# A change to a kernel

A Trainium2 kernel in raw Bass. Each change is traced through the code before it is run; then its result is given, and at the end why.

## The inputs

From the reference program:

~~~python
D_MODEL = 2048
BATCH = 1
SEQ = 256
DEPTH = 1
CHUNK = 64
EPS = 1e-6
GLA_HEADS = 4
GLA_WIDTH = D_MODEL // 2
GLA_DV = GLA_WIDTH // GLA_HEADS
GLA_DK = GLA_DV // 2
GLA_QK = GLA_HEADS * GLA_DK
GLA_GATE_RANK = 16
GLA_TAU = 16.0
MLSTM_HEADS = 4
MLSTM_WIDTH = D_MODEL - GLA_WIDTH
MLSTM_DV = MLSTM_WIDTH // MLSTM_HEADS
MLSTM_DK = MLSTM_DV // 2
MLSTM_QK = MLSTM_HEADS * MLSTM_DK
CONV_WIDTH = 4
IN_SPLITS = (GLA_QK, GLA_QK, GLA_WIDTH, GLA_WIDTH, GLA_GATE_RANK,
             MLSTM_QK, MLSTM_QK, MLSTM_WIDTH, MLSTM_WIDTH, MLSTM_HEADS, MLSTM_HEADS)
IN_COLS = sum(IN_SPLITS)
PEER_HEADS = 8
N_KEYS = 128
N_EXPERTS = N_KEYS * N_KEYS
PEER_QDIM = 256
PEER_TOPK = 16
PEER_BLOCK = 128
PLE_DIM = 256
kernel_name = "hybrid_gla_mlstm_peer_ple"
_drawn_inputs = setup_inputs
def setup_inputs(seed: int = 0) -> dict:
    key = jax.random.key(seed)
    ks = jax.random.split(key, 24)
    f32 = jnp.float32
    def nrm(k, shape, scale):
        return jax.random.normal(k, shape, f32) * scale
    def gain(k, shape):
        return 1.0 + 0.02 * jax.random.normal(k, shape, f32)
    return {
        "x": nrm(ks[0], (BATCH, SEQ, D_MODEL), 1.0),
        "p": nrm(ks[1], (DEPTH, BATCH, SEQ, PLE_DIM), 1.0),
        "norm_mix": gain(ks[2], (DEPTH, D_MODEL)),
        "w_in": nrm(ks[3], (DEPTH, D_MODEL, IN_COLS), D_MODEL ** -0.5),
        "gla_gate_up": nrm(ks[4], (DEPTH, GLA_GATE_RANK, GLA_QK), GLA_GATE_RANK ** -0.5),
        "gla_gate_bias": nrm(ks[5], (DEPTH, GLA_QK), 0.1),
        "gla_norm": gain(ks[6], (DEPTH, GLA_WIDTH)),
        "mlstm_conv_w": nrm(ks[7], (DEPTH, CONV_WIDTH, 2 * MLSTM_QK), CONV_WIDTH ** -0.5),
        "mlstm_conv_b": nrm(ks[8], (DEPTH, 2 * MLSTM_QK), 0.02),
        "mlstm_igate_bias": nrm(ks[9], (DEPTH, MLSTM_HEADS), 0.1),
        "mlstm_fgate_bias": 3.0 + 3.0 * jax.random.uniform(ks[10], (DEPTH, MLSTM_HEADS), f32),
        "mlstm_norm": gain(ks[11], (DEPTH, MLSTM_WIDTH)),
        "w_out": nrm(ks[12], (DEPTH, GLA_WIDTH + MLSTM_WIDTH, D_MODEL), (GLA_WIDTH + MLSTM_WIDTH) ** -0.5),
        "norm_ffn": gain(ks[13], (DEPTH, D_MODEL)),
        "peer_query": nrm(ks[14], (DEPTH, D_MODEL, PEER_HEADS * PEER_QDIM), D_MODEL ** -0.5),
        "peer_sub_keys": nrm(ks[15], (DEPTH, PEER_HEADS, 2, N_KEYS, PEER_QDIM // 2), (PEER_QDIM // 2) ** -0.5),
        "peer_u": nrm(ks[16], (DEPTH, N_EXPERTS, D_MODEL), D_MODEL ** -0.5),
        "peer_v": nrm(ks[17], (DEPTH, N_EXPERTS, D_MODEL), 0.5),
        "norm_ple": gain(ks[18], (DEPTH, D_MODEL)),
        "w_ple": nrm(ks[19], (DEPTH, PLE_DIM, D_MODEL), PLE_DIM ** -0.5),
        "w_ple_gate": nrm(ks[20], (DEPTH, D_MODEL, D_MODEL), D_MODEL ** -0.5),
        "norm_final": gain(ks[21], (D_MODEL,)),
    }
def setup_inputs(seed=0):
    import zlib
    import numpy as np
    out = dict(_drawn_inputs(seed))
    spreads = {}
    factors = {'gla_norm': 24.06,
     'mlstm_conv_b': 3.103,
     'mlstm_igate_bias': 64.0,
     'mlstm_norm': 26.463,
     'norm_ple': 200.0,
     'norm_final': 21.194,
     'norm_ffn': 9.271}
    for name, (base, spread) in spreads.items():
        noise = np.random.default_rng([zlib.crc32(name.encode()), seed]).standard_normal(out[name].shape)
        drawn = base * np.exp(spread * noise) if base else spread * noise
        out[name] = __import__('jax').numpy.asarray(drawn.astype(out[name].dtype))
    for name, factor in factors.items():
        out[name] = (out[name] * factor).astype(out[name].dtype)
    return out
~~~

## The kernel

This version passes the check below. Parts that the changes do not touch are left out, as marked.

~~~python
from contextlib import ExitStack
import concourse.bass as bass
from concourse import mybir
F32 = mybir.dt.float32
F32R = mybir.dt.float32r
BF16 = mybir.dt.bfloat16
I32 = mybir.dt.int32
U32 = mybir.dt.uint32
U8 = mybir.dt.uint8
ALU = mybir.AluOpType
ACT = mybir.ActivationFunctionType
AXX = mybir.AxisListType.X
P = 128
def build(nc, x, p, norm_mix, w_in, gate_up, gate_bias, gla_norm, conv_w, conv_b, ig_bias, fg_bias,
          mlstm_norm, w_out, norm_ffn, peer_query, sub_keys, peer_u, peer_v, norm_ple, w_ple,
          w_ple_gate, norm_final, out):
    _, S, D = x.shape
    NB = S // P
    KT = D // P
    CW = 512
    NQ = 4
    KQ = KT // NQ
# ... lines 23 to 26 left out
    DV = gla_norm.shape[1] // H
# ... lines 28 to 33 left out
    G = NB * PH
    PLE = p.shape[3]
    LEVELS = P.bit_length() - 1
    DEEP = 4
# ... lines 38 to 44 left out
    ND = D // CW
# ... lines 46 to 50 left out
    with ctx:
# ... lines 52 to 70 left out
        raw = next_to("raw", [P, NQ, KQ, CW], F32)
        off_w = used[0]
        w_hi = next_to("w_hi", [P, 2, KQ, CW], F32R)
# ... lines 74 to 78 left out
        ident = next_to("ident", [P, P], F32)
# ... lines 80 to 83 left out
        zero16 = next_to("zero16", [P, CW], BF16)
        diag = next_to("diag", [P, DEEP, P], F32)
        stat = next_to("stat", [P, 64], F32)
        nwt = next_to("nwt", [P, 8], F32)
# ... lines 88 to 97 left out
        tfp = next_to("tfp", [P, 2, KT // 2, P], F32)
# ... lines 99 to 109 left out
        ones = next_to("ones", [P, 1], F32)
# ... lines 111 to 173 left out
        def pair(name):
            return ctx.enter_context(nc.psum_tensor(name, [P, 2 * CW], F32))
        acc = [pair("acc0"), pair("acc1")]
# ... lines 177 to 183 stand in the diff
        hi_first, hi_done, lo_done, slice_used = sem("hi_first"), sem("hi_done"), sem("lo_done"), sem("slice_used")
        acc_free = [sem(f"acc_free{i}") for i in range(2)]
# ... lines 186 to 191 stand in the diff
        smw_hi, smw_lo, sm_ready, smt_ready = sem("smw_hi"), sem("smw_lo"), sem("sm_ready"), sem("smt_ready")
        abs_ready, softp = sem("abs_ready"), sem("softp")
        diff_ready, decay_ready, qk_ready = sem("diff_ready"), sem("decay_ready"), sem("qk_ready")
# ... lines 195 to 219 left out
        u_free, v_free = sem("u_free"), sem("v_free")
# ... lines 221 to 238 left out
        def mix_of(name):
            if name in ("tG2", "tG3"):
                return acc[int(name[-1]) - 2]
            return mix[M[name] % 2]
        def wait_mix(eng, name):
            eng.wait_ge(mix_ready, M[name] + 1)
        def free_sem(name):
            return mix_free[M[name] % 2]
        def take_mix(pe, name):
            m = M[name]
            if m >= n_before_peer and m < n_before_peer + 2:
                pe.wait_ge(peer_taken, 1)
# ... lines 251 to 265 stand in the diff
        last_rows = [(False, 0), (False, 1), (True, 0), (False, 2), (True, 1), (False, 3), (True, 2), (False, 4),
                     (True, 3), (False, 5), (True, 4), (False, 6), (True, 5), (True, 6), (True, 7), (False, 7)]
        L0 = 11
        PH_NO = {"A": 0, "B": 1, "G": 2}
# ... lines 270 to 274 left out
        def tokens_of(phase):
# ... lines 276 to 282 left out
        def query_slice(c, q):
            if c == ND - 1:
                return (qw_t[:, 0], qw_t[:, 1], qw_x[:, :, :], qw_n[:, :, :])[q]
            return (qw_u, qw_v, raw)[c][:, q, :, :]
        first_set = 1 - M["tQ3"] % 2
        first_q, first_sc = mix[first_set][:, 0:2 * P], mix[first_set][:, CW:CW + 2 * NK]
        def q_bank(hh):
            return (mix[1 - first_set] if hh in (2, 3) else acc[0])[:, (hh % 2) * CW:(hh % 2 + 1) * CW]
        def score_bank(hh):
            return acc[1][:, (hh % 2) * CW:(hh % 2 + 1) * CW]
        def qt_of(hh):
            return qt[:, 2 * (hh % 2):2 * (hh % 2) + 2, :]
# ... lines 295 to 306 stand in the diff
                        for q in range(NQ):
                            sp.wait_ge(lo_done, g * NQ + q - NQ + 1)
                            sp.dma_start(raw[:, q, :, :], quarter[q][:, :, col]).then_inc(raw_in[q], 16)
                    with sp.Fori(0, n) as c:
# ... lines 311 to 320 stand in the diff
                sp.dma_start(wsm[:, :, RANK:NSM], wv[:, :, GATES:GATES + 2 * H]).then_inc(wsm_in, 16)
                sp.dma_start(gup[:, :], gate_up[0]).then_inc(gup_in, 16)
                sp.dma_start(gbias[:, 0:1], ig_bias.rearrange("a h -> h a")).then_inc(gb_in, 16)
                sp.dma_start(gbias[:, 1:2], fg_bias.rearrange("a h -> h a")).then_inc(gb_in, 16)
# ... lines 325 to 331 left out
                def query_load(c, q, done):
                    sp.dma_start(query_slice(c, q), quarters[q][:, :, c * CW:(c + 1) * CW]).then_inc(done, 16)
                stream(w_out[0], gB, 2, 0)
                sp.wait_ge(tlo_done, 8)
# ... lines 336 to 338 left out
                for q in range(NQ):
                    sp.wait_ge(lo_done, (gG - 1) * NQ + q + 1)
                    query_load(2, q, q_in[2])
                sp.wait_ge(slice_used, NQ * gG)
                for q in range(NQ):
                    query_load(1, q, q_in[1])
                sp.wait_ge(keyst_ready, 1)
                for q in range(NQ - 1):
                    query_load(3, q, q_in[3])
                sp.wait_ge(xn2_ready, 1)
                query_load(3, NQ - 1, q_in[3])
                sp.wait_ge(q_ready, PH)
                sp.dma_start(nrow[0:1, :], norm_ffn).then_inc(row_in, 16)
                quarter = slices(w_ple_gate[0])
                for q in range(NQ):
                    if q == NQ // 2:
                        sp.wait_ge(v_in[DEEP - 1], 16 * ((TOPK // DEEP) * (G - 1) + len(pe_picks) // DEEP))
                    sp.wait_ge(q_ready, PH)
                    sp.dma_start(raw[:, q, :, :], quarter[q][:, :, 0:CW]).then_inc(raw_in[q], 16)
                stream(w_ple_gate[0], gG + 1, ND - 1, CW)
                for b in range(NB):
                    sp.wait_ge(out_rest[b], 1)
                    sp.dma_start(out[0, b * P:(b + 1) * P, HALF:], hn[:, b, HALF:]).then_inc(out_done, 16)
                    sp.wait_ge(out_ready[b], 1)
                    sp.dma_start(out[0, b * P:(b + 1) * P, 0:HALF], hn[:, b, 0:HALF]).then_inc(out_done, 16)
                sp.wait_ge(out_done, 16 * 2 * NB)
            @block.gpsimd
            def _(pool):
                nc.gpsimd.memset(ident[:, :], 0.0)
# ... lines 368 to 380 stand in the diff
                                        base=0, pattern=[[1, P]], channel_multiplier=-1)
                nc.gpsimd.affine_select(out=sel[:, :, :], in_=sel[:, :, :], compare_op=ALU.not_equal, fill=1.0,
                                        base=0, pattern=[[-1, H], [0, P]], channel_multiplier=1)
                pool.drain().then_inc(const_ready, 1)
                pool.wait_ge(tlo_done, 8)
# ... lines 386 to 389 left out
                nc.gpsimd.tensor_copy(i16[:, :], ti[:, 0, :]).then_inc(const_ready, 1)
# ... lines 391 to 394 left out
                def step(g, e, up, down, lead=0):
# ... lines 396 to 408 left out
                    for i in range(TOPK + lead):
                        if up and i < TOPK:
                            k = i
                            pool.wait_ge(u_free, g * TOPK + k + 1)
# ... lines 413 to 416 left out
                        if down and i >= lead:
                            k = i - lead
                            pool.wait_ge(v_free, (g - 1) * TOPK + k + 1)
# ... lines 420 to 423 left out
                def row_u(g, e, k):
                    pool.wait_ge(u_free, g * TOPK + k + 1)
# ... lines 426 to 428 left out
                def row_v(g, e, k):
                    pool.wait_ge(v_free, g * TOPK + k + 1)
# ... lines 431 to 484 left out
                for for_pe, j in last_rows:
                    k = (pe_picks if for_pe else dve_picks)[j]
                    if for_pe:
                        pool.wait_ge(v_free, (G - 1) * TOPK + j + 1)
                    elif j < DEEP:
                        pool.wait_ge(u_free, G * TOPK + j + 1)
# ... lines 491 to 500 left out
            def _(act):
                def rms_square(src, junk, phase_no, b):
                    act.activation(junk, src, ACT.Square, accum_out=stat[:, 2 * phase_no + b:2 * phase_no + b + 1]).then_inc(ssq_ready, 1)
                def rms_sqrt(n, lo, hi):
                    act.wait_ge(var_ready, n)
                    act.activation(stat[:, 16 + lo:16 + hi], stat[:, 8 + lo:8 + hi], ACT.Sqrt).then_inc(sqrt_ready, 1)
                def t_hi_part(phase, items=range(4)):
                    no = PH_NO[phase]
                    for i in items:
                        act.wait_ge(tf_ready, 4 * no + i + 1)
                        act.activation(part(tokens_of(phase)[0], phase, i), staged(phase, i), ACT.Copy).then_inc(thi_done, 1)
                def split_hi(s):
                    g, q = s // NQ, s % NQ
                    act.wait_ge(raw_in[q], 16 * (g + 1))
# ... lines 515 to 518 left out
                    act.activation(high_of(s), raw[:, q, :, :], ACT.Copy).then_inc(hi_done, 1)
                def copy_out(g, dst, func):
                    act.wait_ge(slice_used, NQ * (g + 1))
                    for b in range(NB):
                        ins = act.activation(dst[:, b, :], acc_view(g)[:, b, :], func, scale=stat[:, 16 + b:17 + b])
                    ins.then_inc(acc_free[g % 2], 1)
                def acc_view(g):
# ... lines 526 to 532 stand in the diff
                rows(pF, norm_ffn.rearrange("a (k p) -> (a k) p", p=P), KT)
# ... lines 534 to 548 stand in the diff
                        act.wait_ge(abs_ready, n + 1)
                        act.activation(e, e, ACT.Exp, scale=-1.0)
                    act.drain()
                    for e, lnv in pieces:
                        act.activation(lnv, e, ACT.Ln, bias=1.0).then_inc(softp, 1)
                dests = {4: (gv[:, :, 0:CW], ACT.Copy), 5: (gv[:, :, CW:2 * CW], ACT.Copy),
                         6: (mv[:, :, 0:CW], ACT.Copy), 7: (mv[:, :, CW:2 * CW], ACT.Copy),
                         8: (y[:, :, 0:CW], ACT.Silu), 9: (y[:, :, CW:2 * CW], ACT.Silu),
                         10: (y[:, :, W2:W2 + CW], ACT.Sigmoid), 11: (y[:, :, W2 + CW:2 * W2], ACT.Sigmoid)}
                def put_out(g):
                    if g == 4:
                        act.wait_ge(src_ready, NB)
# ... lines 561 to 579 left out
                def head_sqrt(no, col):
                    act.wait_ge(hvar_ready, no)
                    act.activation(stat[:, col:col + 8], stat[:, col:col + 8], ACT.Sqrt).then_inc(hsqrt_ready, 1)
# ... lines 583 to 589 left out
                def act_slot(s):
                    if s == 2:
                        rms_square(h[:, 0, :], y[:, 0, :], 0, 0)
                        act.wait_ge(wsm_in, 32)
                        act.activation(wsm_hl[:, :, 0:NSM], wsm[:, :, :], ACT.Copy).then_inc(smw_hi, 1)
# ... lines 595 to 601 left out
                    if s in (18, 19):
                        act.drain()
                        act.wait_ge(const_ready, 1)
# ... lines 605 to 625 left out
                    if s == 47:
                        t_hi_part("B", (0, 1))
                for g in range(NA):
# ... lines 629 to 634 stand in the diff
                split_hi(NQ * gB)
                put_out(NA - 1)
                split_hi(NQ * gB + 1)
                t_hi_part("B", (2, 3))
# ... lines 639 to 649 left out
                def take_first_query():
                    act.wait_ge(q_first, 1)
                    act.activation(qt_of(0)[:, :, 0:P], first_q.rearrange("p (a t) -> p a t", t=P), ACT.Copy).then_inc(qt_first, 1)
                def take_second_query():
                    act.wait_ge(q_second, 1)
                    act.activation(qt_of(1)[:, :, 0:P], q_bank(1).rearrange("p (a t) -> p a t", t=S)[:, :, 0:P],
                                   ACT.Copy).then_inc(qt_second, 1)
# ... lines 657 to 660 left out
                def take_query(hh):
# ... lines 662 to 664 left out
                    first = P if hh < 2 else 0
                    act.activation(qt_of(hh)[:, :, first:], q_bank(hh).rearrange("p (a t) -> p a t", t=S)[:, :, first:],
                                   ACT.Copy).then_inc(qt_ready, 1)
# ... lines 668 to 676 left out
                def gelu_of(g):
                    act.wait_ge(u_free, DEEP + TOPK * (g + 1))
                    act.activation(act_a[:, :], dots[:, :], ACT.Gelu_apprx_tanh).then_inc(gelu_ready, 1)
                def first_gelu():
                    act.wait_ge(u_free, DEEP + FIRST)
                    act.activation(act_a[:, 0:FIRST], dots[:, 0:FIRST], ACT.Gelu_apprx_tanh).then_inc(gelu_half, 1)
                def other_gelu():
                    act.wait_ge(u_free, DEEP + TOPK)
                    act.activation(act_a[:, FIRST:], dots[:, FIRST:], ACT.Gelu_apprx_tanh).then_inc(gelu_ready, 1)
                def first_diags(picks):
# ... lines 687 to 690 left out
                    for k in picks:
                        act.wait_ge(v_free, k + 1)
                        act.activation(diag[:, k % DEEP, :], ident[:, :], ACT.Copy, scale=wgt[:, k:k + 1]).then_inc(diag_ready, 1)
                def diags(g, picks=range(TOPK)):
                    if picks[0] == 0:
                        act.wait_ge(w_ready, g + 1)
                    for k in picks:
                        act.wait_ge(v_free, g * TOPK + k + 1)
                        act.activation(diag[:, k % DEEP, :], ident[:, :], ACT.Copy, scale=wgt[:, k:k + 1]).then_inc(diag_ready, 1)
                def take_ple(c):
                    wait_mix(act, f"pl{c}")
                    act.activation(ple_tile(c), mix_of(f"pl{c}")[:, :].rearrange("p (b n) -> p b n", b=NB), ACT.Copy).then_inc(free_sem(f"pl{c}"), 1)
# ... lines 703 to 748 left out
                for j, k in enumerate(pe_picks):
# ... lines 750 to 753 left out
                    act.wait_ge(v_free, (G - 1) * TOPK + j + 1)
                    act.activation(diag[:, j % DEEP, :], ident[:, :], ACT.Copy, scale=wgt[:, k:k + 1]).then_inc(diag_ready, 1)
                act.wait_ge(v_free, DEEP + (G - 1) * TOPK + 6)
# ... lines 757 to 768 left out
                for g in range(gG, gG + ND):
                    for q in range(NQ):
                        if g * NQ + q >= NQ * gG + 3:
                            split_hi(g * NQ + q)
                        if (g, q) == (gG, 2):
                            act.wait_ge(h_ready, 2 * NB)
                            act.wait_ge(tlo_done, 12)
# ... lines 776 to 786 left out
                for b in range(NB):
# ... lines 788 to 795 left out
                    act.activation(hn[:, b, HALF:], hn[:, b, HALF:], ACT.Copy, scale=stat[:, 22 + b:23 + b]).then_inc(out_rest[b], 1)
            @block.vector
            def _(dve):
                V = nc.vector
                def rms_scale(n, ssq_count, lo, hi):
                    dve.wait_ge(ssq_ready, ssq_count)
                    v, r, t = stat[:, 8 + lo:8 + hi], stat[:, 16 + lo:16 + hi], nwt[:, 0:hi - lo]
                    V.tensor_scalar(v, stat[:, lo:hi], 1.0 / D, EPS, ALU.mult, ALU.add).then_inc(var_ready, 1)
# ... lines 804 to 816 left out
                def t_scale(phase, gain, i):
                    name = f"t{phase}{i}"
                    dve.drain()
# ... lines 820 to 826 stand in the diff
                    dve.drain().then_inc(w_done, 1)
                def t_lo_part(phase, i):
                    dve.wait_ge(thi_done, 4 * PH_NO[phase] + i + 1)
                    hi, lo = tokens_of(phase)
                    V.tensor_tensor(part(lo, phase, i), staged(phase, i), part(hi, phase, i).bitcast(F32),
                                    ALU.subtract).then_inc(tlo_done, 1)
                def split_lo(s):
                    q = s % NQ
                    dve.wait_ge(hi_done, s + 1)
                    if s >= NQ * gG + 3:
                        dve.wait_ge(slice_used, s - 2)
                    elif 2 <= s < NQ * gG:
# ... lines 839 to 859 stand in the diff
                def small_steps(i):
                    m = mix_of(("sm", "smt", "z")[i])
                    wait_mix(dve, ("sm", "smt", "z")[i])
# ... lines 863 to 905 left out
                def differences(lv):
                    if lv >= 2:
                        dve.wait_ge(mix_ready, M[f"lv{lv - 2}"] + 1)
# ... lines 909 to 920 left out
                def take_level(name, lv):
                    wait_mix(dve, name)
                    if name == f"lv{LEVELS}":
                        V.tensor_copy(stx[:, :, :], mix_of(name)[:, 0:H * P].rearrange("p (h t) -> p h t", t=P)).then_inc(free_sem(name), 1)
                        return
                    V.copy_predicated(st[:, :, :, :].rearrange("p b h t -> p (b h) t"),
                                      mask[:, lv, :].unsqueeze(1).to_broadcast([P, NB * H, P]),
                                      mix_of(name)[:, :].rearrange("p (n t) -> p n t", t=P)).then_inc(free_sem(name), 1)
# ... lines 929 to 955 left out
                def copy_heads(name, dst):
                    b = int(name[-1])
                    wait_mix(dve, name)
                    V.tensor_copy(dst[:, b, :], mix_of(name)[:, :]).then_inc(free_sem(name), 1)
# ... lines 960 to 966 left out
                def token_scales():
                    rms_scale(1, 2, 0, 2)
                    for b in range(NB):
                        V.tensor_scalar(diag[:, b, :], ident[:, :], stat[:, 16 + b:17 + b], None, ALU.mult).then_inc(src_ready, 1)
# ... lines 971 to 976 left out
                def dve_slot(s):
# ... lines 978 to 981 left out
                    if s == 4:
                        wait_mix(dve, "rsb")
                        V.tensor_copy(rs_row, mix_of("rsb")[:, 0:S]).then_inc(free_sem("rsb"), 1)
# ... lines 985 to 1006 left out
                    if s == L0 + 3:
                        wait_mix(dve, "cols")
                        V.tensor_copy(stat[:, 40:56], mix_of("cols")[:, 0:16]).then_inc(free_sem("cols"), 1)
# ... lines 1010 to 1023 left out
                    if s == 35:
# ... lines 1025 to 1027 left out
                        V.scalar_tensor_tensor(sv, mix_of("ps")[:, :], KSC, sv, ALU.mult, ALU.mult).then_inc(free_sem("ps"), 1)
                        wait_mix(dve, "psx")
                        sv = stx2[:, :, :].rearrange("p h t -> p (h t)")
                        V.scalar_tensor_tensor(sv, mix_of("psx")[:, 0:H * P], KSC, sv, ALU.mult, ALU.mult).then_inc(free_sem("psx"), 1)
# ... lines 1032 to 1034 left out
                    if s == 37:
                        dn = small[:, 16:24]
                        wait_mix(dve, "den")
                        V.tensor_copy(dn, mix_of("den")[:, 0:8]).then_inc(free_sem("den"), 1)
# ... lines 1039 to 1110 left out
                cols = slice((ND - 1) * CW, D)
# ... lines 1112 to 1181 left out
                def products(g, b, picks=range(TOPK), select=None):
                    for k in picks:
                        dve.wait_ge(u_in[k % DEEP], 16 * (TOPK // DEEP) * g + 16 * (k // DEEP + 1))
                        V.tensor_tensor_reduce(out=u_ring[:, k % DEEP, :], in0=u_ring[:, k % DEEP, :], in1=xn2[:, b, :],
                                               scale=1.0, scalar=0.0, op0=ALU.mult, op1=ALU.add,
                                               accum_out=dots[:, k:k + 1]).then_inc(u_free, 1)
# ... lines 1188 to 1195 left out
                def first_product(k):
# ... lines 1197 to 1201 left out
                    ins.then_inc(u_free, 1)
# ... lines 1203 to 1214 left out
                dve.wait_ge(const_ready, 2)
# ... lines 1216 to 1250 left out
                def add_half(b, pairs, i):
# ... lines 1252 to 1257 left out
                    dve.drain().then_inc(src_ready, 1)
# ... lines 1259 to 1266 left out
                def normed_last():
                    for i in range(2):
                        cols = slice(i * 2 * CW, (i + 1) * 2 * CW)
# ... lines 1270 to 1292 left out
                V.tensor_copy(pt[:, :, :], mix_of("pt")[:, 0:2 * S].rearrange("p (k t) -> p k t", t=S)).then_inc(free_sem("pt"), 1)
# ... lines 1294 to 1330 left out
                def gain_of(c):
                    cols = slice(c * CW, (c + 1) * CW)
# ... lines 1333 to 1354 left out
                cols = slice((ND - 1) * CW, D)
                for b in range(NB):
# ... lines 1357 to 1369 left out
                    V.tensor_scalar(v, stat[:, 6 + b:7 + b], 1.0 / D, EPS, ALU.mult, ALU.add).then_inc(var_ready, 1)
                    V.tensor_tensor(hn[:, b, cols], h[:, b, cols], nrow[:, cols], ALU.mult)
# ... lines 1372 to 1376 left out
            def _(pe):
                T = nc.tensor
                def transposes(phase, items=range(4)):
# ... lines 1380 to 1390 stand in the diff
                            kt = kh * 8 + k
                            o = mix_of(name)[:, k * P:(k + 1) * P]
                            ins = T.transpose(o, src[:, b, kt * P:(kt + 1) * P], ident[:, :])
                        ins.then_inc(mix_ready, 1)
# ... lines 1395 to 1397 left out
                def token_slice(q, lo_count, blocks=range(NB), ks=range(KQ)):
                    hi, lo = tokens_of("G" if lo_count > NQ * gG else "B")
                    w_high, w_low = high_of(lo_count - 1), low_of(lo_count - 1)
                    into = acc_of((lo_count - 1) // NQ)
                    pe.wait_ge(lo_done, lo_count)
                    for k in ks:
                        kt = q * KQ + k
                        for b in blocks:
                            tok = slice(b * P, (b + 1) * P)
                            for n, (a, w) in enumerate(((hi, w_high), (hi, w_low), (lo, w_high))):
                                ins = T.matmul(into[:, b * CW:(b + 1) * CW], a[:, kt, tok], w[:, k, :],
                                               start=(kt == 0 and n == 0), stop=(kt == KT - 1 and n == 2))
                    if blocks[-1] == NB - 1:
# ... lines 1411 to 1425 stand in the diff
                            kt = q * KQ + k
                            if n == 0 and q == 0 and k == KQ // 2:
                                pe.wait_ge(hi_done, 1)
                            for c in range(CW // P):
                                ins = T.matmul(acc[0][:, c * S:(c + 1) * S], w[:, q, k, c * P:(c + 1) * P], a[:, kt, :],
                                               start=(kt == 0 and n == 0 and c % 2 == 0), stop=False, skip_group_check=True)
                    ins.then_inc(slice_used, 1)
                def column_slice(q, lo_count):
                    if lo_count <= 2:
# ... lines 1435 to 1443 stand in the diff
                            kt = q * KQ + k
                            for c in range(CW // P):
                                ins = T.matmul(acc[set_no][:, c * S:(c + 1) * S], w[:, s_slot, k, c * P:(c + 1) * P], a[:, kt, :],
                                               start=(kt == 0 and n == 0 and c % 2 == 0), stop=(kt == KT - 1 and n == 2),
                                               skip_group_check=True)
                    ins.then_inc(slice_used, 1)
                def out_slice(q, lo_count):
                    w_high, w_low, into = high_of(lo_count - 1), low_of(lo_count - 1), acc_of((lo_count - 1) // NQ)
                    pe.wait_ge(hi_done, lo_count)
                    for n, (a, w) in enumerate(((t_hi, w_high), (t_lo, w_high), (t_hi, w_low))):
                        if n == 1 and lo_count == NQ * gB + 3:
                            pe.wait_ge(tlo_done, 8)
                        if n == 2:
                            pe.wait_ge(lo_done, lo_count)
                        for k in range(KQ):
                            kt = q * KQ + k
                            for b in range(NB):
                                ins = T.matmul(into[:, b * CW:(b + 1) * CW], a[:, kt, b * P:(b + 1) * P], w[:, k, :],
                                               start=(kt == 0 and n == 0), stop=(kt == KT - 1 and n == 2))
                    ins.then_inc(slice_used, 1)
                def chunk(g, kind, after=None):
                    begin_chunk(g % 2, g // 2 if g >= 2 else None)
                    for q in range(NQ):
# ... lines 1467 to 1480 stand in the diff
                        ins = T.matmul(m[0:NSM, 0:S], wsm_hl[:, kt, 0:NSM], t_lo[:, kt, :], start=False, stop=(kt == KT - 1), skip_group_check=True)
                    ins.then_inc(mix_ready, 1)
                def level_item(name, lv):
                    take_mix(pe, name)
                    m = mix_of(name)
# ... lines 1486 to 1499 left out
                    ins.then_inc(mix_ready, 1)
                def attend(name, within, across, values):
                    b = int(name[-1])
                    take_mix(pe, name)
                    for n in range(H):
                        o, cols = mix_of(name)[:, n * DV:(n + 1) * DV], slice(n * DV, (n + 1) * DV)
                        ins = T.matmul(o, within[:, b, n, :], values[:, b, cols], start=True, stop=(b == 0))
                        if b == 1:
                            ins = T.matmul(o, across[:, n, :], values[:, 0, cols], start=False, stop=True)
                    ins.then_inc(mix_ready, 1)
                def pe_slot(s):
                    if s == 0:
# ... lines 1512 to 1520 stand in the diff
                        small_products()
                    if s == 4:
                        take_mix(pe, "smt")
                        pe.wait_ge(sm_ready, 1)
                        m = mix_of("smt")
                        T.matmul(m[0:RANK, 0:S], sm_sum[:, 0:RANK], small_t, start=True, stop=True)
                        T.matmul(m[0:H, S:2 * S], sm_sum[:, RANK:RANK + H], small_t, start=True, stop=True)
                        T.matmul(m[0:H, 2 * S:3 * S], sm_sum[:, RANK + H:NSM], small_t, start=True, stop=True).then_inc(mix_ready, 1)
                    if s == 6:
# ... lines 1530 to 1534 left out
                        ins.then_inc(mix_ready, 1)
                    if s == L0:
                        level_item("lvd", LEVELS)
                    if s == L0 + 1:
# ... lines 1539 to 1544 left out
                        ins.then_inc(mix_ready, 1)
# ... lines 1546 to 1548 left out
                        ins.then_inc(mix_ready, 1)
# ... lines 1550 to 1557 left out
                    if s == 33:
# ... lines 1559 to 1564 left out
                        ins.then_inc(mix_ready, 1)
# ... lines 1566 to 1568 left out
                        ins.then_inc(mix_ready, 1)
                    if s == 35:
# ... lines 1571 to 1578 left out
                        ins.then_inc(mix_ready, 1)
# ... lines 1580 to 1587 left out
                pe.wait_ge(tlo_done, 6)
                def transpose_h(c):
# ... lines 1590 to 1595 left out
                    ins.then_inc(mix_ready, 1)
                def after_b(s):
# ... lines 1598 to 1600 left out
                    if r == 1:
                        pe.wait_ge(thi_done, 8)
                    if r in (5, 9, 13):
                        transpose_h(r // 4 - 1)
                    if r == 7:
                        for i in range(2):
# ... lines 1607 to 1610 left out
                            ins.then_inc(mix_ready, 1)
# ... lines 1612 to 1672 left out
                last_transposes(1).then_inc(mix_ready, 1)
# ... lines 1674 to 1679 left out
                query(1, range(0, KQ), (1,)).then_inc(u_slot_read, 1)
# ... lines 1681 to 1684 left out
                for q in range(NQ):
# ... lines 1686 to 1693 left out
                    query(3, range(KQ * q, KQ * q + KQ)).then_inc(v_slot_read if q < NQ - 1 else q_ready, 1)
# ... lines 1695 to 1816 left out
~~~

## The check

Each version is built for the chip and then run in the instruction-level simulator with its race detector on. The run must end, and the outputs must be finite and agree with the reference within bounds. A version can fail by a data race, a semaphore race, a deadlock, NaN or inf, wrong values, a read of memory that it has not written, or a refusal by the build. The simulator fills memory that was never written with NaN and refuses most reads of bytes that still belong to an earlier tile.

## Change 1, to the kernel above

~~~diff
--- before.py
+++ after.py
@@ -177,7 +177,7 @@
         mix = [pair("mix0"), pair("mix1")]
         def sem(name):
             return ctx.enter_context(nc.semaphore(name))
-        x_in = [sem(f"x_in{b}") for b in range(NB)]
+        x_in = [sem(f"x_in{q}") for q in range(NQ)]
         par_first, par_in, wsm_in, gup_in, gb_in = sem("par_first"), sem("par_in"), sem("wsm_in"), sem("gup_in"), sem("gb_in")
         keys_in, nffn_in, nfin_in, p_in, wple_in = (sem(n) for n in ("keys_in", "nffn_in", "nfin_in", "p_in", "wple_in"))
         raw_in = [sem(f"raw_in{q}") for q in range(NQ)]
@@ -186,6 +186,7 @@
         mix_ready = sem("mix_ready")
         mix_free = [sem(f"mix_free{i}") for i in range(2)]
         const_ready, mask_ready = sem("const_ready"), sem("mask_ready")
+        ident_ready, zero_ready = sem("ident_ready"), sem("zero_ready")
         tf_ready, thi_done, tlo_done = sem("tf_ready"), sem("thi_done"), sem("tlo_done")
         ssq_ready, var_ready, sqrt_ready = sem("ssq_ready"), sem("var_ready"), sem("sqrt_ready")
         src_ready = sem("src_ready")
@@ -251,15 +252,19 @@
             elif m >= 2:
                 pe.wait_ge(mix_free[m % 2], m // 2)
         def item(phase, i):
-            return (i % 2, i // 2) if phase in "AB" else (i // 2, i % 2)
+            return (i % 2, i // 2) if phase == "B" else (i // 2, i % 2)
         small_t = y[0:2 * NSM, 0, 0:S]
         ones_pp, rs_row = stx[:, 0, :], stx[:, 1:3, :].rearrange("p b t -> p (b t)")
         def src_blocks(phase):
             return {"A": h, "B": y, "G": h}[phase]
         def part(t, phase, i):
+            if phase == "A":
+                return t[:, 4 * i:4 * i + 4, :]
             b, kh = item(phase, i)
             return t[:, kh * 8:kh * 8 + 8, b * P:(b + 1) * P]
         def staged(phase, i):
+            if phase == "A":
+                return tfp[:, i % 2, :, :].rearrange("p (k b) t -> p k (b t)", b=NB)
             return t_q[:, 4 * i:4 * i + 4, :] if phase == "Q" else (tfp_gate if phase == "G" else tfp)[:, i % 2, :, :]
         dve_picks = range(1, TOPK, 2)
         pe_picks = range(0, TOPK, 2)
@@ -295,12 +300,11 @@
         with nc.Block() as block:
             @block.sync
             def _(sp):
-                HD = D // 2
-                def tokens_in(kh):
-                    for b in range(NB):
-                        sp.dma_start(h[:, b, kh * HD:(kh + 1) * HD],
-                                     x[0, b * P:(b + 1) * P, kh * HD:(kh + 1) * HD]).then_inc(x_in[b], 16)
-                tokens_in(0)
+                def tokens_in(q, blocks=range(NB)):
+                    cols = slice(q * CW, (q + 1) * CW)
+                    for b in blocks:
+                        sp.dma_start(h[:, b, cols], x[0, b * P:(b + 1) * P, cols]).then_inc(x_in[q], 16)
+                tokens_in(0, (0,))
                 def stream(w, g0, n, col0):
                     quarter = slices(w)
                     def chunk(g, col):
@@ -311,10 +315,10 @@
                         chunk(c + g0, bass.ds(c * CW + col0, CW))
                 quarter = slices(w_in[0])
                 for q in range(NQ):
+                    if q in (1, 2):
+                        tokens_in(q)
                     if q == 2:
-                        for b in range(NB):
-                            sp.wait_ge(x_in[b], 16)
-                        tokens_in(1)
+                        tokens_in(3)
                     sp.dma_start(raw[:, q, :, :], quarter[q][:, :, 0:CW]).then_inc(raw_in[q], 16)
                 wv = w_in[0].rearrange("(k p) n -> p k n", p=P)
                 sp.dma_start(wsm[:, :, 0:RANK], wv[:, :, GLR:GLR + RANK]).then_inc(wsm_in, 16)
@@ -368,13 +372,13 @@
                 pool.drain()
                 nc.gpsimd.affine_select(out=ident[:, :], in_=ident[:, :], compare_op=ALU.not_equal, fill=1.0,
                                         base=0, pattern=[[-1, P]], channel_multiplier=1)
+                pool.drain().then_inc(ident_ready, 1)
                 nc.gpsimd.iota(it_i[:, :], pattern=[[1, P]], base=0, channel_multiplier=0)
                 nc.gpsimd.iota(it_p[:, :], pattern=[[0, P]], base=0, channel_multiplier=1)
                 nc.gpsimd.memset(cbias[:, :], 0.0)
                 nc.gpsimd.memset(sel[:, :, :], 0.0)
                 nc.gpsimd.memset(ones[:, :], 1.0)
                 nc.gpsimd.memset(ones_pp, 1.0)
-                nc.gpsimd.memset(zero16[:, :], 0.0)
                 nc.gpsimd.memset(cin[:, :, 0:CONV - 1], 0.0)
                 pool.drain()
                 nc.gpsimd.affine_select(out=cbias[:, :], in_=cbias[:, :], compare_op=ALU.is_ge, fill=BIG,
@@ -526,7 +530,10 @@
                     return acc_of(g)[:, :].rearrange("p (b n) -> p b n", n=CW)
                 def rows(dst0, vec, n, done=par_in):
                     act.dma_start(stack[dst0:dst0 + n, :], vec).then_inc(done, 16)
+                act.dma_start(h[:, 1, 0:CW], x[0, P:2 * P, 0:CW]).then_inc(x_in[0], 16)
                 rows(pM, norm_mix.rearrange("a (k p) -> (a k) p", p=P), KT, par_first)
+                act.wait_ge(ident_ready, 1)
+                act.activation(nwt[:, 7:8], ident[:, 0:1], ACT.Sqrt)
                 rows(pG, gla_norm.rearrange("a (k p) -> (a k) p", p=P), KT // 2)
                 rows(pG + KT // 2, mlstm_norm.rearrange("a (k p) -> (a k) p", p=P), KT // 2)
                 rows(pP, norm_ple.rearrange("a (k p) -> (a k) p", p=P), KT)
@@ -534,15 +541,11 @@
                 rows(pB, gate_bias.rearrange("a (k p) -> (a k) p", p=P), 4)
                 rows(pC, conv_w.rearrange("a t (k p) -> (a t k) p", p=P), 8 * CONV)
                 rows(pCB, conv_b.rearrange("a (k p) -> (a k) p", p=P), 8)
-                act.wait_ge(const_ready, 1)
-                act.activation(nwt[:, 7:8], ones[:, :], ACT.Sqrt)
                 t_hi_part("A", (0,))
                 act.wait_ge(raw_in[0], 16)
-                act.activation(w_hi[:, 0, 0:KQ // 2, :], raw[:, 0, 0:KQ // 2, :], ACT.Copy).then_inc(hi_first, 1)
-                t_hi_part("A", (1,))
                 act.activation(w_hi[:, 0, KQ // 2:, :], raw[:, 0, KQ // 2:, :], ACT.Copy).then_inc(hi_done, 1)
                 split_hi(1)
-                t_hi_part("A", (2, 3))
+                t_hi_part("A", (1,))
                 def softplus_parts():
                     pieces = ((tfp[:, 0, :, :], tfp[:, 1, :, :]), (rowm[0:H, 2, :], rowm[0:H, 3, :]))
                     for n, (e, _) in enumerate(pieces):
@@ -629,6 +632,8 @@
                     for q in range(NQ):
                         if g * NQ + q >= 2:
                             split_hi(g * NQ + q)
+                        if g * NQ + q == 2:
+                            t_hi_part("A", (2, 3))
                         if q == 1 and g >= 5:
                             put_out(g - 1)
                         act_slot(g * NQ + q)
@@ -820,7 +825,7 @@
                     wait_mix(dve, name)
                     dst = staged(phase, i)
                     n, w = dst.shape[1], dst.shape[2]
-                    first = gain + (4 * i if phase == "Q" else 8 * item(phase, i)[1])
+                    first = gain + (4 * i if phase in "AQ" else 8 * item(phase, i)[1])
                     w_done = tq_ready if phase == "Q" else tf_ready
                     V.tensor_tensor(dst, mix_of(name)[:, :].rearrange("p (k t) -> p k t", t=w),
                                     par[:, first:first + n].unsqueeze(2).to_broadcast([P, n, w]), ALU.mult).then_inc(free_sem(name), 1)
@@ -839,21 +844,25 @@
                         dve.wait_ge(slice_used, s - 1)
                     V.tensor_tensor(low_of(s), raw[:, q, :, :], high_of(s).bitcast(F32),
                                     ALU.subtract).then_inc(lo_done, 1)
-                dve.wait_ge(const_ready, 1)
-                dve.drain().then_inc(u_free, DEEP)
-                dve.drain().then_inc(v_free, DEEP)
+                V.memset(zero16[:, :], 0.0).then_inc(zero_ready, 1)
                 wait_mix(dve, "par")
                 V.tensor_copy(par[:, pM:pM + KT], mix_of("par")[:, 0:KT]).then_inc(free_sem("par"), 1)
                 t_scale("A", pM, 0)
+                dve.wait_ge(raw_in[0], 16)
+                V.tensor_copy(w_hi[:, 0, 0:KQ // 2, :], raw[:, 0, 0:KQ // 2, :]).then_inc(hi_first, 1)
+                t_lo_part("A", 0)
+                dve.drain()
+                split_lo(0)
                 t_scale("A", pM, 1)
-                t_lo_part("A", 0)
                 t_lo_part("A", 1)
-                split_lo(0)
                 split_lo(1)
                 t_scale("A", pM, 2)
                 t_scale("A", pM, 3)
                 t_lo_part("A", 2)
                 t_lo_part("A", 3)
+                dve.wait_ge(const_ready, 1)
+                dve.drain().then_inc(u_free, DEEP)
+                dve.drain().then_inc(v_free, DEEP)
                 wait_mix(dve, "parx")
                 V.tensor_copy(par[:, KT:], mix_of("parx")[:, KT:NPAR]).then_inc(free_sem("parx"), 1)
                 V.tensor_tensor(sm_sum[:, :], ident[0:2 * NSM, 0:NSM], ident[0:2 * NSM, NSM:2 * NSM], ALU.add)
@@ -1380,11 +1389,17 @@
                     src = src_blocks(phase)
                     for i in items:
                         name = f"t{phase}{i}"
+                        if phase == "A":
+                            pe.wait_ge(x_in[i], 16 * NB)
+                            take_mix(pe, name)
+                            for k in range(4):
+                                for b in range(NB):
+                                    ins = T.transpose(mix_of(name)[:, (k * NB + b) * P:(k * NB + b + 1) * P],
+                                                      src[:, b, (4 * i + k) * P:(4 * i + k + 1) * P], ident[:, :])
+                            ins.then_inc(mix_ready, 1)
+                            continue
                         b, kh = item(phase, i)
-                        if phase == "A":
-                            pe.wait_ge(x_in[b], 16 * (kh + 1))
-                        else:
-                            pe.wait_ge(src_ready, {"B": NB + kh, "G": 2 * NB + 2 * b + kh}[phase] + 1)
+                        pe.wait_ge(src_ready, {"B": NB + kh, "G": 2 * NB + 2 * b + kh}[phase] + 1)
                         if name not in ("tG2", "tG3"):
                             take_mix(pe, name)
                         for k in range(8):
@@ -1411,15 +1426,17 @@
                         ins.then_inc(slice_used, 1)
                     return ins
                 def first_column_slice(q):
+                    pe.wait_ge(thi_done, q + 1)
                     if q == 0:
                         pe.wait_ge(hi_first, 1)
                     else:
                         pe.wait_ge(hi_done, q + 1)
                     for n, (w, a) in enumerate(((w_hi, t_hi), (w_hi, t_lo), (w_lo, t_hi))):
-                        if n == 2 and q == 0:
-                            transposes("A", (2, 3))
-                        if n == 1 and q == 0:
-                            pe.wait_ge(tlo_done, 2)
+                        if n == 1:
+                            transposes("A", (q + 1,))
+                            pe.wait_ge(tlo_done, q + 1)
+                        if n == 2 and q == 1:
+                            transposes("A", (3,))
                         if n == 2:
                             pe.wait_ge(lo_done, q + 1)
                         for k in range(KQ):
@@ -1435,9 +1452,11 @@
                         return first_column_slice(q)
                     set_no, s_slot = (lo_count - 1) // NQ % 2, q % 2
                     pe.wait_ge(hi_done, lo_count)
+                    if lo_count <= NQ:
+                        pe.wait_ge(thi_done, lo_count)
                     for n, (w, a) in enumerate(((w_hi, t_hi), (w_hi, t_lo), (w_lo, t_hi))):
-                        if n == 1 and lo_count == NQ - 1:
-                            pe.wait_ge(tlo_done, 4)
+                        if n == 1 and lo_count <= NQ:
+                            pe.wait_ge(tlo_done, lo_count)
                         if n == 2:
                             pe.wait_ge(lo_done, lo_count)
                         for k in range(KQ):
@@ -1467,14 +1486,21 @@
                         kind(q, g * NQ + q + 1)
                         if after is not None:
                             after(g * NQ + q)
-                pe.wait_ge(const_ready, 1)
+                def warm(n):
+                    for _ in range(n):
+                        T.matmul(acc[1][:, 0:CW], zero16[:, 0:P], zero16[:, :], start=True, stop=True, skip_group_check=True)
+                pe.wait_ge(zero_ready, 1)
+                warm(6)
+                pe.wait_ge(ident_ready, 1)
                 pe.wait_ge(par_first, 16)
                 T.transpose(mix_of("par")[:, 0:KT], stack[0:KT, :], ident[0:KT, 0:KT]).then_inc(mix_ready, 1)
-                transposes("A", (0, 1))
-                pe.wait_ge(thi_done, 2)
+                transposes("A", (0,))
+                warm(5)
                 def small_products():
                     take_mix(pe, "sm")
                     pe.wait_ge(smw_lo, 1)
+                    pe.wait_ge(thi_done, 4)
+                    pe.wait_ge(tlo_done, 4)
                     m = mix_of("sm")
                     for kt in range(KT):
                         T.matmul(m[0:2 * NSM, 0:S], wsm_hl[:, kt, :], t_hi[:, kt, :], start=(kt == 0), stop=False, skip_group_check=True)
@@ -1512,9 +1538,8 @@
                         take_mix(pe, "parx")
                         pe.wait_ge(par_in, 16 * 7)
                         T.transpose(mix_of("parx")[:, 0:NPAR], stack[:, :], ident[0:NPAR, 0:NPAR]).then_inc(mix_ready, 1)
-                    if s == 1:
-                        pe.wait_ge(thi_done, 4)
                     if s == 2:
+                        pe.wait_ge(const_ready, 1)
                         take_mix(pe, "rsb")
                         pe.wait_ge(src_ready, NB)
                         T.matmul(mix_of("rsb")[:, 0:S], ones_pp, diag[:, 0:NB, :], start=True, stop=True).then_inc(mix_ready, 1)
~~~

### Trace

1. Hunks in order.
- Semaphores: `x_in` goes from one per block (NB=2) to one per column quarter (NQ=4). New `ident_ready`, `zero_ready`.
- Helpers: `item`, `part`, `staged` give phase A a new shape: 4 k-tiles by both blocks.
- SP: token loads become quarter loads `h[:, b, cols]`; the `x_in` wait goes away.
- Pool: a drain increments `ident_ready`; the `zero16` memset leaves.
- ACT: a DMA of block 1, quarter 0; an early Sqrt on `ident`; the first half of `w_hi` moves off ACT; `t_hi_part` A is reordered.
- DVE: `t_scale` gain offset; `zero16` memset; `hi_first` copy; reordered splits; the `const_ready` wait and `u_free`/`v_free` grants come later.
- PE: phase A transposes per quarter, issued inside `first_column_slice`; `thi_done`/`tlo_done` waits per slice; `warm` matmuls into `acc[1]`; `const_ready` wait moves to slot 2.

2. Shapes. `staged("A", i)` is `tfp[:, i%2]`, [P, 8, 128], viewed as [P, 4, 256] with column (k*2+b)*128+t. The transposes write `(k * NB + b) * P`, the same order, filling 4·2·128 = 1024 columns, one mix pair. In `t_scale`, n=4, w=256, and `first = gain + 4 * i`, which is k-tile 4i. `part` is `t[:, 4*i:4*i+4, :]`, also [P, 4, 256]. The layouts agree.

3. `x_in[0]`: 16 from SP (`tokens_in(0, (0,))`) and 16 from ACT's `act.dma_start(h[:, 1, 0:CW], ...)`. The waiter asks for `16 * NB` = 32, the whole total, so no partial count is trusted. Quarters 1 to 3 have two SP DMAs each and the same wait. SP's removed wait only kept two loads apart on a shared semaphore, which quarter semaphores make unnecessary.

4. Does `rms_square(h[:, 0, :], ...)` in slot 2 of ACT still follow the loads? Just before `act_slot(2)`, ACT runs `t_hi_part("A", (2, 3))`, waiting for `tf_ready` 4. That follows DVE's read of tA3, which follows PE's wait on `x_in[3]`, and PE waited on 0 to 2 earlier. Ordered.

5. `zero16` is now written by DVE and signalled by `zero_ready`; PE waits for it before `warm`. `warm` writes `acc[1][:, 0:CW]`, while chunk 0 uses `acc[0]`; the next user of `acc[1]` is PE itself with `start` set, in program order. `ident` reaches PE and ACT through `ident_ready`, incremented by a drain after the select. Any early DVE use of `ident` comes after its later `const_ready` wait.

6. `tfp` reuse: `t_scale("A", 2)` overwrites `tfp[:, 0]`. DVE has by then run `t_lo_part("A", 0)`, which itself waited for `thi_done` 1, so ACT's read is over. `t_scale("A", 3)` stands likewise behind `t_lo_part("A", 1)`.

7. First trip by hand. PE issues par (`mix_ready` 1) and tA0 (2). DVE copies par, scales tA0 (`tf_ready` 1). ACT makes `thi_done` 1. DVE waits `raw_in[0]`, copies the first half, `hi_first` 1. PE enters slice 0: `thi_done` 1 and `hi_first` 1 are met; at k = KQ/2 it needs `hi_done` 1, which ACT gives. At n==1 PE issues tA1 (`mix_ready` 3), then waits `tlo_done` 1, which DVE gives without needing tA1. At n==2 it needs `lo_done` 1, from `split_lo(0)`, which comes before `t_scale("A", 1)`. Slice 0 ends with `slice_used` 1.

8. What comes next on PE? `chunk` calls `kind(q, ...)` and then `after(g * NQ + q)`. Slots follow their slice: the old `if s == 1: pe.wait_ge(thi_done, 4)` served slice 2. So `pe_slot(0)` follows slice 0, and its body begins `take_mix(pe, "parx")`. Before the change, slice 0 had issued `transposes("A", (2, 3))` at n==2, so the PE order was par, tA0, tA1, tA2, tA3, parx. Now tA2 and tA3 are issued in slice 1, after parx.

9. Does the order of mix items matter? `M[name]` gives the bank pair (`M % 2`), the `mix_ready` count waited for, and the free count. The lines that fill M are left out, but the diff does not alter them. Could M already place parx before tA2? With parx at 3, tA3 would be 5, and the old PE, issuing tA3 before parx, would have waited for parx to be freed: a deadlock in a version that passes. With the old issue order the natural numbering is par 0, tA0 1, tA1 2, tA2 3, tA3 4, parx 5.

10. Run it. `take_mix` for parx, m = 5: `pe.wait_ge(mix_free[m % 2], m // 2)` is `mix_free[1] >= 2`. Occupants of pair 1 are tA0 and tA2. `mix_free[1]` has 1, from tA0's scale. The second increment comes from `t_scale("A", 2)`, whose `wait_mix` asks for `mix_ready >= 4`. `mix_ready` stands at 3, and the next increment must come from PE, which is held at parx. The branch on `n_before_peer` does not apply to so early an item.

11. Can another engine release it? DVE runs `t_scale("A", 1)` (frees pair 0), `t_lo_part("A", 1)`, `split_lo(1)` (needs `hi_done` 2, which ACT gives), then halts in `t_scale("A", 2)`. ACT passes `split_hi(1)` and `t_hi_part("A", (1,))`, and stops in `t_hi_part("A", (2, 3))` for `tf_ready` 3 at the latest. No `mix_free[1]` increment is reachable. PE and DVE wait on each other on every schedule.

12. Remaining places: had M swapped parx (4) and tA3 (5), parx would pass but raise `mix_ready` to 4 and let DVE read tA2 before it is written, a race; that numbering is unnatural. In slice 1, tA3's `take_mix` needs only tA1 freed, so that part alone would not block. `small_products` waits for `thi_done` and `tlo_done` 4, after all A parts.

13. Weighing. Layout, token loads, `zero16` and `tfp` reuse hold. The moved transposes leave parx ahead of tA2 and tA3 on PE while its ring position still expects them first. The forecast is a deadlock right after the first slice, with PE at `mix_free[1] >= 2` and DVE at `mix_ready >= 4`.

Verdict before the run: it deadlocks (chance of passing: 4 in 100).

### Result

The version deadlocked.

~~~text
DeadlockException: Deadlock detected!
simulate(): machine quiescent with 14 timeline(s) still parked — deadlock:
  Core 0: DVE waits for PE, PE waits for ACT, ACT waits for DVE.
  The program has branches, so an instruction said to be still to come may never run.
  Core 0: DVE is stuck at I-3049 (TensorTensor, kernel.py:830): mix_ready (Sem124) is 3 and must be >= 4. PE I-4991 (Matmult, kernel.py:1540) would add 1, but comes 1 instruction after I-4990, where PE is stuck; 43 more instructions would add to it.
  Core 0: PE is stuck at I-4990 (EventSemaphore, just before kernel.py:1540): mix_free1 (Sem126) is 1 and must be >= 2. ACT I-2853 (Activation, kernel.py:707) would add 1, but comes 436 instructions after I-2170, where ACT is stuck; 21 more instructions would add to it.
  Core 0: ACT is stuck at I-2170 (Activation, kernel.py:515): tf_ready (Se
~~~

## Trying a fix

Step 10 found it: PE, held before kernel.py:1540 with `mix_free1` at 1 of 2, is its `parx` wait; DVE's `mix_ready` 3 of 4 is `tA2`. `parx` must follow `tA3` but precede slice 2's wait for `lo_done` 3, since DVE takes `parx` before `split_lo(2)`: slot 1 does both.

~~~diff
--- before.py
+++ after.py
@@ -1535,5 +1535,5 @@
                     ins.then_inc(mix_ready, 1)
                 def pe_slot(s):
-                    if s == 0:
+                    if s == 1:
                         take_mix(pe, "parx")
                         pe.wait_ge(par_in, 16 * 7)
~~~

Slice 1 now issues `tA2` and `tA3`, needing one `mix_free[1]` and two `mix_free[0]` increments, all reachable. DVE's third A scale then frees pair 1 for `parx`, before slice 2 needs `lo_done` 3. The item order is the old one again. What remains is a fault in left-out lines that the deadlock hid, such as a reader of `par` or `zero16` ordered by a wait that moved; the printed waits cover those seen. Chance of passing: 85 in 100.

The patched version passed the check.

The run confirms slot 1 for `parx`; the patched version was not run on a chip. It cures the fault and restores the old item order with the change intact. It gives up issuing `parx` before slice 1. By the printed waits, another place is inside slice 1, right after `transposes("A", (3,))`; it was not run. That `split_lo(2)` comes after DVE's copy of `parx` is printed: from the definition of `split_lo` to that copy, DVE calls only `split_lo(0)` and `split_lo(1)`. No hunk was tested alone.

## Why change 1 failed

The deciding rule is `pe.wait_ge(mix_free[m % 2], m // 2)` in `take_mix`: an item needs every earlier item of its pair released, so PE has to issue those first. The old kernel was protected by `transposes("A", (2, 3))` inside slice 0, ahead of `pe_slot(0)`. A chip would hang too, since the waits cannot be met: the Trainium skill's page on debugging hangs lists unsatisfiable semaphore waits as a cause.

The trace in hindsight. Step 8 found the deciding order, and steps 10 and 11 ran it to the values reported for PE and DVE. ACT's stop at `tf_ready` is the one that step 11 allowed for.

Step 9 rested on left-out lines, since the table M is not printed; it inferred `parx` at 5 from the old issue order. The failing run settles this: under the printed rule a wait of `parx` on pair 1 for 2 is possible only for m = 5. That also closes the alternative of step 12, `parx` at 4, which would wait on pair 0.

The message names a later ACT instruction as what would add to `mix_free1`; the nearer source is `t_scale("A", 2)` on DVE, as step 10 says. The trace named no second fault, and the patched version showed none.

To carry over. When a change delays the PE items of a numbered ring of PSUM pairs, list the engine's new issue order against the ring numbers: an item issued ahead of a lower-numbered one of the same pair waits for a release that only the later item can bring about.
